# Transformer block: gated FFN, attention with spatial gating, second FFN, cache outputs

A Trainium2 kernel in Tile, and a series of changes to it. Each change is traced through the code, then its result is given.

The kernel runs a gated FFN, a mixer of attention and spatial gating, an output projection and a second gated FFN over 1056 token columns, with a layer norm after each FFN and after the output projection. Most matmul operands are split into a high and a low F32R part, and three products per pair accumulate in one of eight PSUM banks. For each FFN, `quarter` transposes 264 columns at a time into `xr` and `xq` tiles, and `sums` then forms the operand differences `T1` to `T4` in place in `xr` for the seven-product block scheme of `quad`. The norm ahead of the second FFN and the differences are generators in `self.bg`; `pump` advances only the first of them between matmuls, so tracing interleaves them with the matrix work. Data dependencies on tiles, and slot counts such as eight `f` slots in `xa` and seven in `xb`, order the engines.

## The inputs

The reference program's inputs, by name, type and shape:

~~~text
x_prompt: float32 [1, 1024, 1024]
x_sample: float32 [8, 4, 1024]
cache_k: float32 [1, 8, 1024, 8, 64]
cache_v: float32 [1, 8, 1024, 8, 64]
ffn1_w_in: float32 [1, 1024, 5632]
ffn1_w_out: float32 [1, 2816, 1024]
ln1_g: float32 [1, 1024]
ln1_b: float32 [1, 1024]
w_in: float32 [1, 1024, 2560]
sgu_w: float32 [1, 4, 128, 128]
sgu_b: float32 [1, 4, 128]
sgu_v_g: float32 [1, 512]
sgu_v_b: float32 [1, 512]
out_a_g: float32 [1, 512]
out_b_g: float32 [1, 512]
w_out: float32 [1, 1024, 1024]
ln2_g: float32 [1, 1024]
ln2_b: float32 [1, 1024]
ffn2_w_in: float32 [1, 1024, 5632]
ffn2_w_out: float32 [1, 2816, 1024]
ln3_g: float32 [1, 1024]
ln3_b: float32 [1, 1024]
~~~

## The kernel

This version passes the check below. Parts that the changes do not touch are left out, as marked.

~~~python
import math
from itertools import islice
from contextlib import ExitStack
import numpy as np
import concourse.bass as bass
import concourse.tile as tile
from concourse import mybir
F32 = mybir.dt.float32
F32R = mybir.dt.float32r
I32 = mybir.dt.int32
AF = mybir.ActivationFunctionType
OP = mybir.AluOpType
PS = bass.MemoryType.PSUM
ET = mybir.EngineType
DR = bass.MemoryType.DRAM
D = 1024
FF = 2816
NF = FF // 128
T = 1056
NP = 1024
NS = 32
CN = (384, 384, 288)
CS = (slice(0, 384), slice(384, 768), slice(768, 1056))
KT = 8
HB = 264
RB = 88
QS = tuple(slice(n * HB, (n + 1) * HB) for n in range(4))
PROD = (("X", "B11"), ("Y", "T2"), ("E", "T1"), ("F", "T3"), ("X", "B21"), ("E", "B22"), ("F", "T4"))
EPS = 1e-5
ALPHA = 2.0 ** 0.25
MAGIC = float(0x5F3759DF)
NEG = -1e30
def _count(d):
    return (((d >= 0) & (d <= 128)).astype(np.int64) + ((d >= 0) & (d <= 512) & (d % 4 == 0))
            + ((d >= 0) & (d <= 2048) & (d % 16 == 0)))
def _logn(n):
    return np.where(n > 0, np.log(np.maximum(n, 1)), NEG).astype(np.float32)
def _constants():
    p = np.arange(128)[:, None]
    c = np.arange(1024)[None, :]
    toep = _logn(_count(p - (c - 896)))
    row = np.arange(128)
    b4, t = row // 32, row % 4
    i = np.arange(128)
    old = np.concatenate([(i // 4) * 16 + i % 4, 512 + np.arange(512)])
    smask = np.full((2, 128, 672), NEG, np.float32)
    new = np.arange(32)
    for g in range(2):
# ... lines 49 to 51 left out
        smask[g, :, 640:] = _logn(np.where(own, _count(d), 0))
    hmask = (np.arange(8)[None, :] == ((row % 32) // 4)[:, None]).astype(np.float32)
    j = np.arange(128)
    tril = (j[:, None] <= j[None, :]).astype(np.float32)
# ... lines 56 to 61 left out
    def __init__(self, part):
        self.part = part
    def __getitem__(self, i):
        p, k, c = i
        if isinstance(k, slice):
            h = k.start // 2
            assert k.stop <= 2 * h + 2
            return self.part[h][p, k.start - 2 * h:k.stop - 2 * h, c]
        return self.part[k // 2][p, k % 2, c]
class Wide:
    def __init__(self):
        self.part = []
    def __getitem__(self, i):
        p, c = i
        h = c.start // 512
        assert c.stop <= 512 * h + 512
        return self.part[h][p, c.start - 512 * h:c.stop - 512 * h]
class Net:
    def __init__(self, tc, a):
        self.tc, self.nc, self.a = tc, tc.nc, a
        self.es = ExitStack()
    def pool(self, es, name, bufs=1, **kw):
        return es.enter_context(self.tc.tile_pool(name=name, bufs=bufs, **kw))
    banks = None
    cut = 4
    def bank(self, use="acc"):
        if self.banks:
            return self.psum.tile([128, 512], F32, name=use, tag=use, bufs=self.banks[use])
        return self.psum.tile([128, 512], F32, name="acc", tag="acc", bufs=8)
    def tmp(self):
        return self.tp.tile([128, T], F32, name="tmp", tag="tmp", bufs=self.tmp_bufs)
    @staticmethod
    def ctiles(c):
        return (128, 128, 128 if c < 2 else NS)
    def slot(self, pool, name, dt=F32R, shape=(128, 2, T)):
        return pool.tile(list(shape), dt, name=name, tag="f", bufs=8 if pool is self.xa else 7)
    def new_x(self):
        self.xh = Pairs([self.slot(self.xa, "xh") for _ in range(4)])
        self.xl = Pairs([self.slot(self.xa, "xl") for _ in range(4)])
    def stile(self, name="s"):
        return self.sp.tile([128, T], F32, name=name, tag="s", bufs=self.sbufs)
    def row(self):
        return self.stile("row")[:, :D]
    def sm(self, shape, tag, bufs=4, dt=F32):
        return self.small.tile(shape, dt, name=tag, tag=tag, bufs=bufs)
# ... lines 107 to 130 left out
    def loads_to(self, n):
        if self.held is not None:
            n = min(n, self.held)
        while self.nraw < min(n, len(self.raws)):
# ... lines 135 to 137 left out
            raw = pool.tile([128, 1024], F32, name="raw", tag="raw", bufs=bufs)
# ... lines 139 to 142 left out
    def hilo(self, src, key):
# ... lines 144 to 152 left out
        wh = pool.tile([128, 512], F32R, name="wh", tag="wh", bufs=bufs)
        wl = pool.tile([128, 512], F32R, name="wl", tag="wl", bufs=bufs)
# ... lines 155 to 160 left out
    def steps_to(self, n):
        nc = self.nc
        while self.nstep < min(n, len(self.steps)):
# ... lines 164 to 168 left out
            if so:
# ... lines 170 to 174 left out
                if s == 0:
                    s1 = self.fp.tile([128, 512], F32, name="wsum", tag="wsum", bufs=1) if c == 0 else self.s1t
# ... lines 177 to 189 left out
            if s == 0:
                self.ready[u] = []
                self.s1 = self.fp.tile([128, 512], F32, name="wsum", tag="wsum", bufs=1)[:]
# ... lines 193 to 202 left out
    def weight(self, key, ahead=1):
        u = self.nget
        assert self.units[u][0] == key, (self.units[u][0], key)
        self.nget += 1
        last = min(len(self.units) - 1, u + ahead)
        self.steps_to(self.step0[last] + 2)
        return self.ready.pop(u)
    def sums_of(self, key):
# ... lines 211 to 215 left out
        for n in range(7):
# ... lines 217 to 219 left out
            yield r if key[1] == "so" else r[0]
    def mm3(self, out, pairs, first=True, last=True):
        n = 3 * len(pairs)
        i = 0
# ... lines 224 to 227 left out
    def load_rows(self, n):
# ... lines 229 to 238 left out
        return src
    def quarter(self, n, rows, g=None, b=None):
        nc = self.nc
        j, h = divmod(n, 2)
        pool = self.xa if j else self.xb
        sh = (128, 2, 4, HB)
        if h == 0:
            self.xr[j] = [self.slot(pool, "xr", F32, sh) for _ in range(2)]
        for a in range(2):
            x = self.xq[j, a, h] = self.slot(pool, "xq", F32R, sh)
            raw = self.xr[j][a]
            for kk in range(4):
                k = 4 * a + kk
                p = self.bank()
                for r, t in enumerate(rows):
                    nc.tensor.transpose(p[:, r * RB:(r + 1) * RB], t[:RB, k * 128:(k + 1) * 128], self.ident[:RB, :RB])
                if g is None:
                    nc.scalar.activation(raw[:, h, kk], p[:, :HB], AF.Copy)
                else:
                    nc.scalar.activation(raw[:, h, kk], p[:, :HB], AF.Identity, scale=self.vec[:, g + k:g + k + 1],
                                         bias=self.vec[:, b + k:b + k + 1])
                if kk % 2:
                    ks = slice(kk - 1, kk + 1)
                    if g is None:
                        nc.vector.tensor_copy(x[:, 0, ks], raw[:, h, ks])
                    else:
                        nc.scalar.activation(x[:, 0, ks], raw[:, h, ks], AF.Copy)
                    nc.vector.tensor_sub(x[:, 1, ks], raw[:, h, ks], x[:, 0, ks].bitcast(F32))
                    yield
        for a in range(2):
            nc.sync.dma_start(self.zx[j][a][:, :, h], self.xr[j][a][:, h])
    def sums(self, j):
        nc = self.nc
        r1, r2 = self.xr[j]
        b11, b12, b21, b22 = r1[:, 0], r1[:, 1], r2[:, 0], r2[:, 1]
        for nm, a in (("B11", (0, 0)), ("B21", (1, 0)), ("B22", (1, 1))):
            self.xo[nm, j] = self.xq[(j, *a)]
        xa, xb = self.xa, self.xb
        for nm, dst, in0, in1, pool in (("T1", b11, b12, b11, xb), ("T3", b12, b22, b12, (xa, xb)[j]),
                                        ("T2", b22, b22, b11, (xb, xa)[j]), ("T4", b21, b21, b22, xa)):
            nc.vector.tensor_sub(dst, in0, in1)
            t = self.xo[nm, j] = self.slot(pool, "xo", F32R, (128, 2, 4, HB))
            nc.scalar.activation(t[:, 0], dst, AF.Copy)
            nc.vector.tensor_sub(t[:, 1], dst, t[:, 0].bitcast(F32))
            yield
    def back_gen(self, c, src, g, b):
        nc = self.nc
        cs = CS[c]
        for k in range(KT):
# ... lines 288 to 292 left out
            else:
                nc.scalar.activation(self.z[:, k, cs], p[:, :CN[c]], AF.Identity, scale=self.vec[:, g + k:g + k + 1],
                                     bias=self.vec[:, b + k:b + k + 1])
            if k % 2:
                ks = slice(k - 1, k + 1)
# ... lines 298 to 302 left out
                yield
    def to_rows(self, ps, t0, n, more=False):
        for k in range(KT):
            self.nc.tensor.matmul(ps[k // 4][:n, (k % 4) * 128:(k % 4 + 1) * 128], self.z[:, k, t0:t0 + n], self.ident[:],
                                  is_transpose=True, start=not more or k % 4 == 0, stop=not more)
    def moments(self, ps, n, fill=None):
        nc = self.nc
        st = self.sm([128, 2, 6], "st")
        mv = self.sm([128, 2], "mv")
        for i in range(2):
            nc.vector.bn_stats(st[:n, i], ps[i][:n])
        nc.vector.bn_aggr(mv[:n], st[:n])
        if fill is None:
            return mv, self.rsqrt1(mv[:n, 1:2], n)
        v, y, t = (self.sm([128, 1], "r1" + x, 6)[:n] for x in "vyt")
        nc.scalar.activation(y, mv[:n, 1:2], AF.Sqrt, bias=self.eps[:n])
        nc.vector.tensor_scalar(v, mv[:n, 1:2], EPS, -0.5, op0=OP.add, op1=OP.mult)
        fill(mv)
        nc.vector.reciprocal(y, y)
        nc.vector.tensor_scalar(t, y, v, y, op0=OP.mult, op1=OP.mult)
        nc.vector.tensor_scalar(y, t, 1.5, y, op0=OP.add, op1=OP.mult)
        return mv, y
    def rsqrt1(self, var, n):
        nc = self.nc
        v, y, t = (self.sm([128, 1], "r1" + x, 6)[:n] for x in "vyt")
        nc.vector.tensor_scalar(v, var, EPS, 0.5, op0=OP.add, op1=OP.mult)
        nc.vector.tensor_scalar(y.bitcast(I32), v.bitcast(I32), 1, None, op0=OP.logical_shift_right)
        nc.vector.tensor_scalar(y.bitcast(I32), y.bitcast(I32), -1.0, MAGIC - 2.0 ** 22 - 2.0 ** 31, op0=OP.mult, op1=OP.add)
        for _ in range(3):
            nc.vector.tensor_scalar(t, y, v, y, op0=OP.mult, op1=OP.mult)
            nc.vector.tensor_scalar(y, t, 1.5, y, op0=OP.subtract, op1=OP.mult)
        return y
    def norm_rows(self, ps, n, dst, fill=None):
        nc = self.nc
        mv, r = self.moments(ps, n, fill)
        nb = self.sm([128, 1], "nb")
        nc.vector.tensor_scalar(nb[:n], mv[:n, 0:1], -1.0, r, op0=OP.mult, op1=OP.mult)
        for i in range(2):
            nc.scalar.activation(dst[:n, i * 512:(i + 1) * 512], ps[i][:n], AF.Identity, scale=r, bias=nb[:n])
    def norm_groups(self, groups, n, g):
        nc = self.nc
        w = self.fp.tile([128, 6 * g], F32, name="grp", tag="grp", bufs=2)[:n]
        mv = w[:, :2 * g].rearrange("p (g a) -> p g a", a=2)
        v, y, t, nb = (w[:, (2 + i) * g:(3 + i) * g] for i in range(4))
        keep = []
        for i, ps in enumerate(groups):
            st = self.sm([128, 2, 6], "st")
            for h in range(2):
                nc.vector.bn_stats(st[:n, h], ps[h][:n])
            nc.vector.bn_aggr(mv[:, i], st[:n])
            keep.append(ps)
            yield
        nc.vector.tensor_scalar(v, mv[:, :, 1], EPS, 0.5, op0=OP.add, op1=OP.mult)
        nc.vector.tensor_scalar(y.bitcast(I32), v.bitcast(I32), 1, None, op0=OP.logical_shift_right)
        nc.vector.tensor_scalar(y.bitcast(I32), y.bitcast(I32), -1.0, MAGIC - 2.0 ** 22 - 2.0 ** 31, op0=OP.mult, op1=OP.add)
        for _ in range(3):
            nc.vector.tensor_mul(t, y, y)
            nc.vector.tensor_mul(t, t, v)
            nc.vector.scalar_tensor_tensor(y, t, 1.5, y, op0=OP.subtract, op1=OP.mult)
        nc.vector.scalar_tensor_tensor(nb, mv[:, :, 0], -1.0, y, op0=OP.mult, op1=OP.mult)
        rows = []
        for i, ps in enumerate(keep):
            rows.append(self.row())
            for h in range(2):
                nc.scalar.activation(rows[i][:n, h * 512:(h + 1) * 512], ps[h][:n], AF.Identity, scale=y[:, i:i + 1], bias=nb[:, i:i + 1])
        return rows
    lag, pace0, rowpace, pace2 = 3, 1.0, 1.0, 1.0
    def pump(self, n=1.0):
        self.due += n
        while self.due >= 1.0 and self.bg:
            self.due -= 1.0
            if next(self.bg[0], self) is self:
                self.bg.pop(0)
        if not self.bg:
            self.due = 0.0
    def drain(self):
        while self.bg:
            self.pump()
    def ffn_units(self, i):
        wi, wo = self.a[f"ffn{i}_w_in"][0], self.a[f"ffn{i}_w_out"][0]
        wi_r = wi.rearrange("(k p) c -> p k c", p=128)
        def col(f, up):
            return wi_r[:, :, up * FF + f * 128:up * FF + (f + 1) * 128]
        u = [((i, "in", f, up), [col(f, up)], 128) for up in range(2) for f in range(2)]
        u += [((i, "pair", q, up), [col(2 * q, up), col(2 * q + 1, up)], 128) for q in range(1, NF // 2) for up in range(2)]
        def out(f):
            return ((i, "out", f), [wo[f * 128:(f + 1) * 128]], None)
        def so(m, cs):
            return ((i, "so", m, cs), [wo[(4 * c + 2) * 128:(4 * c + 6) * 128, m * 256:(m + 1) * 256]
                                       .rearrange("(f p) c -> p f c", p=128) for c in cs], 256)
        return (u + [out(f) for p in self.PLAIN for f in (2 * p, 2 * p + 1)] + [so(*v) for v in self.VISITS]
                + [out(NF - 2), out(NF - 1)])
    PLAIN = (0, 9)
    VISITS = [(0, (0,)), (1, (0,)), (2, (0, 1)), (3, (0, 1)), (0, (1, 2)), (1, (1, 2)), (2, (2, 3)), (3, (2, 3)), (0, (3,)), (1, (3,))]
    fixed = {2: {ET.DVE, ET.Activation, ET.Pool}}
    def ffn(self, i, ready, last, started=None):
        nc = self.nc
        if True:
            gs = {}
            gd, gd2 = self.gd[i - 1], self.gd2[i - 1]
            raws, G = {}, {}
            plain = [f for p in self.PLAIN for f in (2 * p, 2 * p + 1)]
            def store(f, s):
                nc.sync.dma_start(gd[f][:], s[:])
            def first():
                s = [self.tmp(), self.tmp()]
                ws = {}
                for up, n in ((up, n) for up in range(2) for n in range(4)) if i == 1 else ((up, n) for n in range(4) for up in range(2)):
                    j, h = divmod(n, 2)
                    if up == 0:
                        ready(n)
                    for f in range(2):
                        if n == 0:
                            ws[up, f] = self.weight((i, "in", f, up), ahead=int(i == 2 and (not up or not f)))
                        wh, wl = ws[up, f]
                        p = self.bank()[:, :HB]
                        for k in range(KT):
                            if k % 2 == 0 and self.bg:
                                self.pump(self.pace)
                            x = self.xq[j, k // 4, h]
                            ks = slice(k * 128, (k + 1) * 128)
                            for q, (w, z) in enumerate(((wh, 0), (wh, 1), (wl, 0))):
                                nc.tensor.matmul(p, w[:, ks], x[:, z, k % 4], start=k == 0 and q == 0,
                                                 stop=k == KT - 1 and q == 2)
                        if up == 0:
                            nc.scalar.activation(s[f][:, QS[n]], p, AF.Silu)
                        else:
                            nc.vector.scalar_tensor_tensor(s[f][:, QS[n]], p, 0.5, s[f][:, QS[n]], op0=OP.mult, op1=OP.mult)
                        if n == 3 and (i == 2 or up):
                            self.steps_to(self.step0[self.nget] + min(7, 4 * up + 2 * f + 2))
                        if i == 1 and n == 3 and not up:
                            self.steps_to(self.step0[self.nget + f] + 2)
                self.drain()
                for f in range(2):
                    store(f, s[f])
            def quad(q):
                s = [self.stile(), self.stile()]
                for up in range(2):
                    B, u, c = {}, {}, {}
                    for n, (wh, wl) in enumerate(self.sums_of((i, "pair", q, up))):
                        nm, xo = PROD[n]
                        for j in range(2):
                            new = (nm, j) not in B
                            if new:
                                B[nm, j] = self.bank()[:, :HB]
                            p = B[nm, j]
                            x = self.xo[xo, j]
# ... lines 450 to 457 left out
                            if n == 0:
                                u[j] = self.fp.tile([128, 2, HB], F32, name="u", tag="u", bufs=3)
# ... lines 460 to 498 left out
            def stage(q, s):
                c, pp = divmod(q - 1, 2)
                (b11, b12), (b21, b22) = ([t[:].rearrange("p (j h t) -> p j h t", j=2, h=2)[:, :, h] for h in range(2)] for t in s)
                for n, dst, in0, in1 in ((0, b11, None, None), (4, b21, None, None), (5, b22, None, None), (2, b11, b12, b11),
# ... lines 503 to 505 left out
                    t = self.sp.tile([128, 2, 2, HB], F32R, name="gst", tag="s", bufs=self.sbufs)
# ... lines 507 to 511 left out
            def couple(c, n, pool):
# ... lines 513 to 518 left out
                for pp in range(2):
                    if n == 6 and pp == 1:
                        t = self.tp.tile([128, T], F32R, name="gc", tag="tmp", bufs=self.tmp_bufs)
                    else:
                        t = self.sp.tile([128, T], F32R, name="gc", tag="s", bufs=self.sbufs)
                    self.tc.keep_in_program_order(nc.sync.dma_start(t[:].bitcast(F32), gd2[c][n][:, pp]))
                    G[c, n].append(t[:])
            def second(c, n):
                couple(c, n, self.xb if n < 3 else None)
            def visit(v):
                m, cs = self.VISITS[v]
                B = {}
# ... lines 531 to 574 left out
            def gload(f):
                raws[f] = self.stile("graw")
                self.tc.keep_in_program_order(nc.sync.dma_start(raws[f][:], gd[f][:]))
            def gsplit(f, pool):
                g = gs[f] = self.slot(pool, "g")
                nc.scalar.activation(g[:, 0], raws[f][:], AF.Copy)
                nc.vector.tensor_sub(g[:, 1], raws[f][:], g[:, 0].bitcast(F32))
            def down_rows(p):
# ... lines 583 to 585 left out
                nxt = []
                after = last()
                def rows(n):
                    nxt.append([self.bank(), self.bank()])
                    self.to_rows(nxt[-1], *self.TT[n], True)
                rows(0)
                for n, (t0, cnt) in enumerate(self.TT):
                    if n + 1 < len(self.TT):
                        rows(n + 1)
                    ps = nxt.pop(0)
                    ts = slice(t0, t0 + cnt)
                    for h in range(2):
                        hs = slice(h * 512, (h + 1) * 512)
                        self.mm3(ps[h][:cnt], [((gs[f][:, 0, ts], gs[f][:, 1, ts]), (w[0][:, hs], w[1][:, hs]))
                                               for f, w in zip(fs, ws)], False)
                        if self.bg:
                            self.pump(self.pace * self.rowpace)
                    if prev:
# ... lines 604 to 606 left out
            def down(p):
# ... lines 608 to 616 left out
                for c in range(3):
                    cs = CS[c]
                    for m in range(8):
                        ms = slice(m * 128, (m + 1) * 128)
                        ps = self.bank()
                        self.mm3(ps[:, :CN[c]], [((w[0][:, ms], w[1][:, ms]), (gs[f][:, 0, cs], gs[f][:, 1, cs]))
                                              for f, w in zip(fs, ws)])
                        zz = self.z[:, m, cs]
                        if p == 0:
                            nc.vector.scalar_tensor_tensor(zz, zz, ALPHA, ps[:, :CN[c]], op0=OP.mult, op1=OP.add)
                        else:
                            nc.vector.tensor_add(zz, ps[:, :CN[c]], zz)
                        if self.bg:
                            self.pump(self.pace)
            first()
            if started:
                started()
            for q in range(1, NF // 2):
                quad(q)
                if q <= 8:
                    self.shift(8 * (i - 1) + q - 1)
            for p in self.PLAIN:
                down(p)
            second(1, 1)
            second(1, 2)
            self.u2 = self.slot(self.xa, "u2", F32)
            for v in range(len(self.VISITS)):
                visit(v)
            if i in self.fixed:
                with self.tc.manual_schedule(engines=self.fixed[i]):
                    down_rows(NF // 2 - 1)
            else:
                down_rows(NF // 2 - 1)
    def zload(self):
        self.z = Pairs([self.slot(self.xb, "z", F32) for _ in range(4)])
        for j in range(2):
            for q in range(4):
                self.tc.keep_in_program_order(self.nc.sync.dma_start(
                    self.z.part[q][:, :, j * 2 * HB:(j + 1) * 2 * HB],
                    self.zx[j][q // 2][:, 2 * (q % 2):2 * (q % 2) + 2].rearrange("p m h t -> p m (h t)")))
    def open_banks(self, split=None):
        if self.pes:
            self.pes.close()
        self.pes = ExitStack()
        self.psum = self.pool(self.pes, "psum", 8, space=PS)
        self.banks = split
    pes = None
    def setup(self):
# ... lines 665 to 673 left out
        self.ident = self.const.tile([128, 128], F32, name="ident")
        nc.sync.dma_start(self.ident[:], a["c_ident"])
        self.vec = self.const.tile([128, 44], F32, name="vec")
        self.eps = self.const.tile([128, 1], F32, name="eps")
        nc.gpsimd.memset(self.eps[:], EPS)
    def vectors(self):
        nc, a = self.nc, self.a
        st = self.const.tile([44, 128], F32, name="vecrows")
        self.V = {}
        r = 0
        for n in ("ln1_g", "ln1_b", "ln2_g", "ln2_b", "out_a_g", "out_b_g", "sgu_b"):
            src = a[n].rearrange("o (k p) -> (o k) p", p=128) if n != "sgu_b" else a[n][0]
            k = src.shape[0]
            self.tc.keep_in_program_order(nc.scalar.dma_start(st[r:r + k], src))
            self.V[n] = r
            r += k
        def turn():
            p = self.bank()
            nc.tensor.transpose(p[:, :r], st[:r], self.ident[:r, :r])
            nc.vector.tensor_copy(self.vec[:], p[:, :r])
        return turn
    def final_ln(self):
        nc, a = self.nc, self.a
        gbb = self.slot(self.xb, "gbb", F32)
# ... lines 698 to 700 left out
        def out(i, t):
            t0, n = self.TT[i]
            nc.sync.dma_start(a["out_y_p"][0, t0:t0 + n] if t0 < NP else a["out_y_s"].rearrange("b t d -> (b t) d"), t[:n])
        def after(i, ps):
            n = self.TT[i][1]
            t = self.row()
            def gains(mv):
                for h in range(2):
                    hs = slice(h * 512, (h + 1) * 512)
                    nc.vector.scalar_tensor_tensor(t[:n, hs], ps[h][:n], mv[:n, 0:1], gb[:n, hs], op0=OP.subtract, op1=OP.mult)
# ... lines 711 to 722 left out
        def tok(name, col, hf):
            for q in range(2):
                u.append((("tok", name, hf, q), [w[q * 512:(q + 1) * 512, col + hf * 256:col + (hf + 1) * 256]
                          .rearrange("(k p) c -> p k c", p=128)], 256))
        def qk(p):
            u.append((("q", p), [wr[:, :, p * 128:(p + 1) * 128]], 128))
            u.append((("k", p), [wr[:, :, 512 + p * 128:512 + (p + 1) * 128]], 128))
# ... lines 730 to 736 left out
    ORDER = [("qk", 0), ("v", 0), ("vb", 0), ("vb", 1), ("qk", 1), ("u", 0), ("u", 1), ("fin", 0), ("qk", 2), ("v", 1),
             ("qk", 3), ("swap", 0), ("wb", 0)]
    def out_units(self):
        w = self.a["w_out"][0].rearrange("(k p) c -> p k c", p=128)
        return [(("wo", i, c), [w[:, (4 if c < 0 else 0):(8 if c < 0 else 4), i * 256:(i + 1) * 256]], 256)
                for c in (-1, 0) for i in range(4)]
    def out_part(self, m, w, k0, ps, cs):
        wh, wl = w
        o = [k * 256 + (m % 2) * 128 for k in range(4)]
        self.mm3(ps, [((wh[:, o[k]:o[k] + 128], wl[:, o[k]:o[k] + 128]), (self.xh[:, k0 + k, cs], self.xl[:, k0 + k, cs]))
                      for k in range(4)])
# ... lines 748 to 751 left out
        def load(m):
            o = self.tmp()
            for c in range(3):
                nc.sync.dma_start(o[:, CS[c]], self.zd[c][:, m])
            ld.append(o)
# ... lines 757 to 770 left out
    TT = [(n * 128, 128) for n in range(8)] + [(NP, NS)]
# ... lines 772 to 786 left out
    def gating(self):
# ... lines 788 to 790 left out
        vb = gp.tile([128, 9, 512], F32, name="vb")
        gv = gp.tile([128, 512], F32, name="gv")
        bv = gp.tile([128, 512], F32, name="bv")
        wt = gp.tile([128, 4, 128], F32, name="wt")
        wbd = gp.tile([32, 4, 32], F32, name="wbd")
        sb = gp.tile([32, 4], F32, name="sb")
        w4 = gp.tile([4, 4, 4], F32, name="w4")
        tril = gp.tile([128, 128], F32, name="tril")
        ss = gp.tile([128, 9], F32, name="ss")
        sbg = self.vec[:, self.V["sgu_b"]:self.V["sgu_b"] + 4]
        def first():
            nc.sync.dma_start(gv[:], a["sgu_v_g"].to_broadcast([128, 512]))
            nc.sync.dma_start(bv[:], a["sgu_v_b"].to_broadcast([128, 512]))
            wg = vb[:, 0].rearrange("p (g j) -> p g j", g=4)
            nc.sync.dma_start(wg, a["sgu_w"][0].rearrange("g i j -> i g j"))
            nc.sync.dma_start(tril[:], a["c_tril"])
            p = self.bank()
            for g in range(4):
                nc.tensor.transpose(p[:, g * 128:(g + 1) * 128], wg[:, g], self.ident[:])
            nc.vector.tensor_mul(wt[:], p[:].rearrange("p (g i) -> p g i", g=4), tril[:, None, :].to_broadcast([128, 4, 128]))
            nc.vector.tensor_copy(w4[:], wt[:4, :, :4])
            nc.gpsimd.memset(wbd[:], 0.0)
            for b in range(8):
                nc.sync.dma_start(wbd[b * 4:b * 4 + 4, :, b * 4:b * 4 + 4], w4[:])
                nc.sync.dma_start(sb[b * 4:b * 4 + 4, :], a["sgu_b"][0, :, 0:4].rearrange("g t -> t g"))
            nc.gpsimd.memset(ss[:], 1.0)
            yield 0.5
        def vproj(hf):
            def ev(n, cnt, p):
                nc.scalar.activation(vb[:cnt, n, hf * 256:(hf + 1) * 256], p[:cnt, :256], AF.Copy)
                if hf == 1:
                    norm(n, cnt)
# ... lines 823 to 846 left out
        def uproj(hf):
# ... lines 848 to 856 left out
            yield from self.tok_proj("u", hf, ev)
        def scale(n0):
            v = ss[:, n0:n0 + 3]
            nc.vector.tensor_scalar(v, v, 1.0 / 512, EPS, op0=OP.mult, op1=OP.add)
# ... lines 861 to 879 left out
    def values(self, hf, vs, vd):
        nc, a = self.nc, self.a
        def ev(n, cnt, p):
# ... lines 883 to 888 left out
            t = self.ap.tile([128, 256], F32, name="vo", tag="vo", bufs=2)
# ... lines 890 to 892 left out
        yield from self.tok_proj("v", hf, ev)
    def new_rows(self, out, rows, src, cols, last):
        self.nc.sync.dma_start(rows[:, cols], src)
        if last:
            self.nc.sync.dma_start(self.a[out][0, :, NP - 4:].rearrange("b t h d -> b t (h d)"),
                                   rows[:].rearrange("(b t) c -> b t c", t=4))
    def value_pair(self, p, vd):
# ... lines 900 to 904 left out
        for h in range(2):
            v = self.ap.tile([128, 8, 128], F32R, name="vhl", tag="vhl", bufs=3)
# ... lines 907 to 910 left out
    def qk_pair(self, p, out):
# ... lines 912 to 932 left out
        for nm in ("q", "k"):
            f = fs[nm]
            if nm == "q":
                nc.gpsimd.tensor_copy(self.qs[:, p], f[:, NP:])
                qq = []
                for s in range(2):
                    r = slice(64 * s, 64 * s + 64)
                    o = slice(64 - 64 * s, 128 - 64 * s)
                    h = self.ap.tile([128, NP], F32R, name="qh", tag="qh", bufs=self.qb)
                    l = self.ap.tile([128, NP], F32R, name="ql", tag="ql", bufs=self.qb)
# ... lines 943 to 947 left out
            else:
                nc.gpsimd.tensor_copy(self.ks[:, p], f[:, NP:])
                for s in range(2):
                    r = slice(64 * s, 64 * s + 64)
                    o = slice(64 - 64 * s, 128 - 64 * s)
                    kk = self.ap.tile([128, NP], F32R, name="kk", tag="kk", bufs=self.qb)
# ... lines 954 to 957 left out
    def key_rows(self, p, f):
# ... lines 959 to 970 left out
        t = self.ap.tile([32, 128], F32, name="ksn", tag="ksn", bufs=1)
# ... lines 972 to 974 left out
    def attention(self, heads, vd, od, need, late):
        nc = self.nc
        P, V, O = {}, {}, {}
        def scores(h, j):
# ... lines 979 to 983 left out
            for i in (2 * j, 2 * j + 1):
                nk = (i + 1) * 128
                pt = self.ap.tile([128, 256 * (j + 1)], F32, name="ps", tag=f"ps{j}", bufs=2)
# ... lines 987 to 1008 left out
        def pv():
# ... lines 1010 to 1020 left out
            if j == 0 and s == 0:
                O[p] = self.ap.tile([128, NP], F32, name="oa", tag="oa", bufs=1)
            oa = O[p]
            t = self.ap.tile([64, 256], F32, name="oadd", tag="oadd", bufs=1)
# ... lines 1025 to 1030 left out
        def values(h, j):
            for m in range(j + 1):
# ... lines 1033 to 1039 left out
                hi = self.ap.tile([128, 2, 256], F32R, name="ph", tag="ph", bufs=self.depth + 1)
                lo = self.ap.tile([128, 2, 256], F32R, name="pl", tag="pl", bufs=self.depth + 1)
# ... lines 1042 to 1064 left out
    def sample_pool(self):
# ... lines 1066 to 1068 left out
        hm = sp.tile([128, 8], F32, name="hm")
        nc.scalar.dma_start(hm[:], self.a["c_hmask"])
        od = sp.tile([128, 2, 64], F32, name="od")
        nc.gpsimd.memset(od[:], 0.0)
        return es, sp, hm, od
    def samples(self, p, sp, hm, od):
# ... lines 1075 to 1077 left out
        qbd = sp.tile([128, 8, 8, 4], F32, name="qbd", tag="qbd", bufs=1)
# ... lines 1079 to 1084 left out
        def window(dst, src, b):
            nc.sync.dma_start(dst[:, 0], src[b, 0:512, pc].rearrange("(e s) c -> e s c", s=16)[:, 0:4])
            nc.sync.dma_start(dst[:, 1:], src[b, 512:, pc].rearrange("(n q) c -> q n c", q=128))
        for G in range(2):
            kT = sp.tile([128, 4, 640], F32, name="kv", tag="kv", bufs=1)
            for b in range(4):
                kn = sp.tile([128, 5, 128], F32, name="kn", tag="kn", bufs=3)
# ... lines 1092 to 1105 left out
            pt = sp.tile([128, 672], F32, name="pt", tag="pt", bufs=1)
# ... lines 1107 to 1118 left out
            v = sp.tile([128, 4, 5, 128], F32, name="kv", tag="kv", bufs=1)
# ... lines 1120 to 1122 left out
            pT = sp.tile([128, 6, 128], F32, name="pT", tag="pT", bufs=1)
# ... lines 1124 to 1144 left out
            om = sp.tile([128, 2, 64], F32, name="om", tag="om", bufs=1)
# ... lines 1146 to 1160 left out
    def mixer(self, od, first):
        nc, a = self.nc, self.a
        with ExitStack() as es:
            ap = self.ap = self.pool(es, "att")
            self.qb = 2
            toep = self.toep = ap.tile([128, 1024], F32, name="toep")
            nc.sync.dma_start(toep[:], a["c_toep"])
            self.zero = ap.tile([128, 128], F32, name="zero")
            nc.gpsimd.memset(self.zero[:], 0.0)
            heads = self.heads
            self.os = ap.tile([128, 4, NS], F32, name="os")
            self.qs = ap.tile([128, 4, NS], F32, name="qs")
            self.ks = ap.tile([128, 4, NS], F32, name="ks")
            self.vs = ap.tile([NS, 512], F32, name="vs")
# ... lines 1175 to 1177 left out
            def beside(gen):
                for n, cost in enumerate(gen):
                    yield cost
                    if n == 3 and self.kp:
                        yield from self.kp
                        self.kp = None
# ... lines 1184 to 1217 left out
            def need(step):
                while step not in done:
                    next(fill)
            def late(j, oa):
                if j == 0:
                    for _ in side:
                        pass
                    need(("swap", 0))
                    self.norm = self.mix_norm(od, self.pool(self.rms, "rms", side="right"))
                self.norm(j, oa)
# ... lines 1228 to 1244 left out
    def older(self):
        for e in self.rest:
            e[0] -= 1
        while self.rest and self.rest[0][0] <= 0:
            self.chunk(self.rest.pop(0)[1])
# ... lines 1250 to 1262 left out
    def run(self):
        nc, a = self.nc, self.a
        with self.es:
# ... lines 1266 to 1269 left out
            od = [dp.tile([128, NP], F32, name=f"od{q}") for q in range(3)]
            self.obT = [dp.tile([128, T], F32, name=f"obT{q}") for q in range(4)]
            self.vd = [dp.tile([NP, 256], F32, name=f"vd{q}") for q in range(2)]
            zd = self.zd = [dp.tile([128, KT, CN[c]], F32, name=f"zd{c}") for c in range(3)]
            self.zb = [dp.tile([128, T], F32, name=f"zb{m}") for m in range(KT)]
            self.rms = ExitStack()
            self.nk = dp.tile([NS, 512], F32, name="nk")
            self.nv = dp.tile([NS, 512], F32, name="nv")
            self.gd = [[dp.tile([128, T], F32, name=f"gd{i}_{f}") for f in range(NF)] for i in range(2)]
            self.gd2 = [[[dp.tile([128, 2, T], F32, name=f"gc{i}_{c}_{n}") for n in range(7)] for c in range(4)] for i in range(2)]
            zxs = [[[dp.tile([128, 4, 2, HB], F32, name=f"zx{i}_{j}_{a}") for a in range(2)] for j in range(2)] for i in range(2)]
            with ExitStack() as es:
# ... lines 1282 to 1288 left out
                turn, src = [], []
                def ready(n):
                    for _ in self.quarter(n, rows[n]):
                        pass
                    if n == 1:
                        turn.append(self.vectors())
                    if n == 2:
                        turn[0]()
                    if n < 2:
                        rows[n + 2] = self.load_rows(n + 2)
                    if n == 1:
                        self.held = None
                        self.loads_to(4)
                    if n % 2:
                        self.bg.append(self.sums(n // 2))
                def back(c, rows):
                    for _ in range(self.lag):
                        yield
# ... lines 1307 to 1311 left out
                def after(n, ps):
                    t = self.row()
                    self.norm_rows(ps, self.TT[n][1], t, lambda mv: None)
                    src.append((t, self.TT[n][1]))
                    if n % 3 == 2:
                        self.bg.append(back(n // 3, src[-3:]))
                self.ffn(1, ready, lambda: after)
                self.heads = {p: [] for p in range(4)}
                first = self.qk_pair(0, self.heads[0])
                for _ in range(16):
                    next(first)
                self.drain()
                self.fp = None
            with self.tc.manual_schedule(engines=self.fixmix) if self.fixmix else ExitStack():
                self.mixer([t[:] for t in od], first)
            self.rms.close()
            with ExitStack() as es:
                self.open_banks()
                self.xb = self.pool(es, "xb2", reuse_waits="tile")
                self.fp = self.pool(es, "f2", reuse_waits="tile")
                self.sp, self.sbufs = self.fp, 7
                self.zx = zxs[1]
                self.wo = []
                z0 = [self.slot(self.xb, "za", F32, (128, 4, 2 * HB)) for _ in range(2)]
                z1 = [self.stile("zb") for _ in range(4)]
                def zz(j, m):
                    if j == 0:
                        return z0[m // 4][:, m % 4]
                    return z1[m // 2][:, (m % 2) * 2 * HB:(m % 2 + 1) * 2 * HB]
                for j in range(2):
                    for m in range(KT):
                        nc.sync.dma_start(zz(j, m), self.zb[m][:, j * 2 * HB:(j + 1) * 2 * HB])
                ends = []
                def ln2(n):
                    j, h = divmod(n, 2)
                    rows = []
                    for r in range(3):
                        ps = [self.bank(), self.bank()]
                        t0 = h * HB + r * RB
                        for k in range(KT):
                            nc.tensor.matmul(ps[k // 4][:RB, (k % 4) * 128:(k % 4 + 1) * 128], zz(j, k)[:, t0:t0 + RB],
                                             self.ident[:], is_transpose=True, start=True, stop=True)
                        rows.append(self.row())
                        self.norm_rows(ps, RB, rows[-1], lambda mv: None)
                        yield
                    for _ in range(self.lag):
                        yield
                    yield from self.quarter(n, rows, self.V["ln2_g"], self.V["ln2_b"])
                    ends.append(n)
                def turn(n):
                    j, h = divmod(n, 2)
                    for r in range(3):
                        ps = [self.bank(), self.bank()]
                        t0 = h * HB + r * RB
                        for k in range(KT):
                            nc.tensor.matmul(ps[k // 4][:RB, (k % 4) * 128:(k % 4 + 1) * 128], zz(j, k)[:, t0:t0 + RB],
                                             self.ident[:], is_transpose=True, start=True, stop=True)
                        yield ps
                def late(n, lag):
                    for _ in range(lag):
                        yield
                    yield from self.quarter(n, rows2[n], self.V["ln2_g"], self.V["ln2_b"])
                    ends.append(n)
                def groups(n):
                    rows2[n] = yield from self.norm_groups(turn(n), RB, 3)
                rows2 = {}
                for n in range(3):
                    self.project_out(n, zz)
                    if n < 2:
                        self.bg.append(ln2(n))
                fixed = self.tc.manual_schedule(engines={ET.DVE})
                fixed.__enter__()
                s0 = self.sums(0)
                self.bg += [groups(2), islice(s0, 2), late(2, 4), groups(3), s0, late(3, 3), self.sums(1)]
                self.project_out(3, zz)
                def ready(n):
                    while n not in ends:
                        self.pump()
                self.ffn(2, ready, self.final_ln, lambda: fixed.__exit__(None, None, None))
                self.drain()
                self.pes.close()
    def project_out(self, n, zz):
        nc = self.nc
        j, h = divmod(n, 2)
        for m in range(8):
            if n == 0 and m % 2 == 0:
                self.wo.append(self.weight(("wo", m // 2, 0), ahead=int(m < 6)))
            ps = self.bank()[:, :HB]
            self.out_part(m, self.wo[m // 2], 0, ps, QS[n])
            z = zz(j, m)[:, h * HB:(h + 1) * HB]
            nc.vector.tensor_add(z, ps, z)
            if n == 3 and m % 2:
                self.steps_to(self.step0[self.nget] + m + 1)
            if self.bg:
                self.pump(self.pace * self.pace2)
    def shift(self, n):
        b, kv = divmod(n, 2)
        src, dst = (("cache_k", "out_ksmp"), ("cache_v", "out_vsmp"))[kv]
        self.tc.keep_in_program_order(self.nc.sync.dma_start(self.a[dst][0, b, 0:NP - 4], self.a[src][0, b, 4:NP]))
    def mix_norm(self, od, op):
        nc, a = self.nc, self.a
        ones = op.tile([128, 128], F32, name="ones")
        nc.gpsimd.memset(ones[:], 1.0)
        oaT = op.tile([128, 4, T], F32, name="oaT")
# ... lines 1416 to 1418 left out
        def chunk(c):
            cs = CS[c]
            b = self.bank()
            for q in range(4):
                sq = op.tile([128, CN[0]], F32, name="sq", tag="sq", bufs=2)[:, :CN[c]]
                nc.scalar.activation(sq[:], oaT[:, q, cs], AF.Square)
                nc.tensor.matmul(b[:, :CN[c]], ones[:], sq[:], start=q == 0, stop=q == 3)
            v, y, t = (op.tile([128, 384], F32, name="r" + x, tag="r" + x, bufs=1)[:, :CN[c]] for x in "vyt")
            nc.scalar.activation(y, b[:, :CN[c]], AF.Sqrt, scale=1.0 / 512, bias=self.eps[:])
            nc.vector.tensor_scalar(v, b[:, :CN[c]], -0.5 / 512, -0.5 * EPS, op0=OP.mult, op1=OP.add)
            nc.vector.reciprocal(y, y)
            nc.vector.tensor_tensor(t, y, y, op=OP.mult)
            nc.vector.tensor_tensor(t, t, v, op=OP.mult)
            nc.vector.scalar_tensor_tensor(y, t, 1.5, y, op0=OP.add, op1=OP.mult)
            for q in range(4):
                g = self.V["out_a_g"] + q
# ... lines 1435 to 1438 left out
        def norm(j, oa):
            js = slice(j * 256, (j + 1) * 256)
            nc.gpsimd.tensor_scalar(oaT[:, 3, js], oa[:, js], 1.0, 0.0, op0=OP.mult, op1=OP.add)
            if j > 0:
                self.rest.append([self.slack, j - 1])
        self.chunk = chunk
        return norm
_INS = ["x_prompt", "x_sample", "cache_k", "cache_v", "ffn1_w_in", "ffn1_w_out", "ln1_g", "ln1_b", "w_in", "sgu_w", "sgu_b",
        "sgu_v_g", "sgu_v_b", "out_a_g", "out_b_g", "w_out", "ln2_g", "ln2_b", "ffn2_w_in", "ffn2_w_out", "ln3_g", "ln3_b"]
_OUTS = [("out_y_p", (1, 1024, 1024)), ("out_y_s", (8, 4, 1024)), ("out_kp", (1, 1, 1024, 8, 64)), ("out_vp", (1, 1, 1024, 8, 64)),
         ("out_ksmp", (1, 8, 1024, 8, 64)), ("out_vsmp", (1, 8, 1024, 8, 64)), ("out_vn", (1, 8, 4, 512))]
def kernel(**inputs):
# ... lines 1451 to 1455 left out
    aps = {n: nc.dram_tensor(n, x.shape, mybir.dt.from_np(x.dtype), kind="ExternalInput").ap() for n, x in arrays.items()}
    aps.update({n: nc.dram_tensor(n, sh, F32, kind="ExternalOutput").ap() for n, sh in _OUTS})
# ... lines 1458 to 1462 left out
~~~

## The check

Each version is built for the chip and then run in the instruction-level simulator with its race detector on. The run must end, and the outputs must be finite and agree with the reference within bounds. A version can fail by a data race (a PSUM bank conflict among them), a semaphore race, a deadlock, NaN or inf, wrong values, a read of memory that it has not written, or a refusal by the build. The simulator fills memory that was never written with NaN and refuses most reads of bytes that still belong to an earlier tile. Tile gives a tile its slot at its first write; tiles of one tag take their slots in the order in which the code first writes them, while other ready work may be reordered; a deadlock over slots is found when the kernel is built.

## Change 1, to the kernel above

~~~diff
--- before.py
+++ after.py
@@ -1,5 +1,4 @@
 import math
-from itertools import islice
 from contextlib import ExitStack
 import numpy as np
 import concourse.bass as bass
@@ -395,7 +394,7 @@
     PLAIN = (0, 9)
     VISITS = [(0, (0,)), (1, (0,)), (2, (0, 1)), (3, (0, 1)), (0, (1, 2)), (1, (1, 2)), (2, (2, 3)), (3, (2, 3)), (0, (3,)), (1, (3,))]
     fixed = {2: {ET.DVE, ET.Activation, ET.Pool}}
-    def ffn(self, i, ready, last, started=None):
+    def ffn(self, i, ready, last):
         nc = self.nc
         if True:
             gs = {}
@@ -629,8 +628,6 @@
                         if self.bg:
                             self.pump(self.pace)
             first()
-            if started:
-                started()
             for q in range(1, NF // 2):
                 quad(q)
                 if q <= 8:
@@ -1358,36 +1355,15 @@
                         yield
                     yield from self.quarter(n, rows, self.V["ln2_g"], self.V["ln2_b"])
                     ends.append(n)
-                def turn(n):
-                    j, h = divmod(n, 2)
-                    for r in range(3):
-                        ps = [self.bank(), self.bank()]
-                        t0 = h * HB + r * RB
-                        for k in range(KT):
-                            nc.tensor.matmul(ps[k // 4][:RB, (k % 4) * 128:(k % 4 + 1) * 128], zz(j, k)[:, t0:t0 + RB],
-                                             self.ident[:], is_transpose=True, start=True, stop=True)
-                        yield ps
-                def late(n, lag):
-                    for _ in range(lag):
-                        yield
-                    yield from self.quarter(n, rows2[n], self.V["ln2_g"], self.V["ln2_b"])
-                    ends.append(n)
-                def groups(n):
-                    rows2[n] = yield from self.norm_groups(turn(n), RB, 3)
-                rows2 = {}
-                for n in range(3):
+                for n in range(4):
                     self.project_out(n, zz)
-                    if n < 2:
-                        self.bg.append(ln2(n))
-                fixed = self.tc.manual_schedule(engines={ET.DVE})
-                fixed.__enter__()
-                s0 = self.sums(0)
-                self.bg += [groups(2), islice(s0, 2), late(2, 4), groups(3), s0, late(3, 3), self.sums(1)]
-                self.project_out(3, zz)
+                    self.bg.append(ln2(n))
                 def ready(n):
                     while n not in ends:
                         self.pump()
-                self.ffn(2, ready, self.final_ln, lambda: fixed.__exit__(None, None, None))
+                    if n == 3:
+                        self.bg += [self.sums(0), self.sums(1)]
+                self.ffn(2, ready, self.final_ln)
                 self.drain()
                 self.pes.close()
     def project_out(self, n, zz):
~~~

The change drops the `manual_schedule` of DVE and the `groups`/`late` path, so that all four quarters go through `ln2` and `sums(0)` and `sums(1)` are queued in `ready(3)`. Two things are to be checked: whether every `self.xo` entry is filled before `quad` reads it, and whether each `f` slot that `quarter` and `sums` take in `xa` and `xb` is released by work not waiting on it.

`sums(j)` stores `B11`, `B21` and `B22` from `xq[j, 0, 0]`, `xq[j, 1, 0]` and `xq[j, 1, 1]`, then one `T` tile before each of four yields. `first` calls `ready(n)` only where `up == 0`, so `ready(3)` runs once, and its loop ends after `ln2(3)` has traced the last half of `xr[1]`. The two generators queued there are exhausted by the time `self.drain()` returns, before `quad(1)`. All 14 `xo` entries, seven names of `PROD` times two, are filled.

In `xb`, `za` 2, `xr` 2, `xq` 4, then `T1`, `T2` of j=0 and `T1`, `T3` of j=1 make 12 first writes over 7 slots. Five releases serve them: both `za` after `ln2(1)`'s transposes, `xq[0, 0, 1]` after `first`'s n=1 matmuls, `r1` after `T2`'s opening `tensor_sub`, `r2` after `T4`. In `xa`, the eight `xh`/`xl` slots, none read as such after `project_out(3)`, take six j=1 tiles and `T3`, `T4` of j=0. `T2` and `T4` of j=1 follow `r1` of `xr[1]` and `xq[1, 0, 1]`. No releasing operation waits on the tile it admits.

Verdict: it passes the check.

Result: the version passed the check.

## Change 2, to the kernel above

~~~diff
--- before.py
+++ after.py
@@ -1379,7 +1379,7 @@
                     self.project_out(n, zz)
                     if n < 2:
                         self.bg.append(ln2(n))
-                fixed = self.tc.manual_schedule(engines={ET.DVE})
+                fixed = ExitStack()
                 fixed.__enter__()
                 s0 = self.sums(0)
                 self.bg += [groups(2), islice(s0, 2), late(2, 4), groups(3), s0, late(3, 3), self.sums(1)]
@@ -1387,7 +1387,9 @@
                 def ready(n):
                     while n not in ends:
                         self.pump()
-                self.ffn(2, ready, self.final_ln, lambda: fixed.__exit__(None, None, None))
+                    if n == 3:
+                        self.bg += [self.sums(0), self.sums(1)]
+                self.ffn(2, ready, self.final_ln)
                 self.drain()
                 self.pes.close()
     def project_out(self, n, zz):
~~~

The change replaces the `manual_schedule` of DVE by an empty `ExitStack`, drops the `started` callback, and makes `ready(3)` append `sums(0)` and `sums(1)` to `self.bg`. Two things are to be checked: whether `sums` forms its in-place differences exactly once from the original halves of each `self.xr[j]`, and whether the `f` slots its `xo` tiles take are released by work not waiting on them.

The line `self.bg += [groups(2), islice(s0, 2), late(2, 4), groups(3), s0, late(3, 3), self.sums(1)]` stays. `pump` advances only `self.bg[0]`, so when `late(3, 3)` puts 3 into `ends`, `s0` has made all four differences of `xr[0]`; the old `sums(1)` is still queued. `ready(3)` then appends a fresh `sums(0)` and `sums(1)`, and both are finished by the time `self.drain()` returns, before `quad(1)`.

The first pass leaves `b11` = T1 = B12−B11, `b12` = T3 = B22−B12, `b22` = T2 = B22−T1 and `b21` = T4 = B21−T2. The second pass starts from these. It gives `b11` = T3−T1, `b12` = T2−T3 = B11, `b22` = T2−(T3−T1) = B12 and `b21` = T4−B12, and rebinds all four `xo` names for each `j`.

The eight extra `f` tiles find slots: a first-pass `T` tile has no reader after its own `tensor_sub`, as `quad` has not begun. The empty `ExitStack` needs no exit. The build completes, but `quad` multiplies B12 where `PROD` names `T2` and B11 where it names `T3`, so both `out_y` outputs are wrong.

Verdict: it gives wrong values.

Result: the version gave wrong values.

~~~text
output 0 (1, 1024, 1024): relative error 1.341e+00 (under 2e-2 is asked for); farthest at (0, 846, 471): -124.38683319091797 for 128.071044921875
output 1 (8, 4, 1024): relative error 1.390e+00 (under 2e-2 is asked for); farthest at (1, 1, 763): 99.47972106933594 for -127.60955047607422
output 2 (1, 1, 1024, 8, 64): relative error 4.782e-07 (under 2e-2 is asked for); farthest at (0, 0, 272, 3, 0): -12.926965713500977 for -12.926983833312988
output 3 (1, 1, 1024, 8, 64): relative error 4.781e-07 (under 2e-2 is asked for); farthest at (0, 0, 217, 6, 21): -17.182981491088867 for -17.183000564575195
output 4 (1, 8, 1024, 8, 64): relative error 1.392e-07 (under 2e-2 is asked for); farthest at (0, 3, 1023, 6, 29): 13.107834815979004 for 13.10784912109375
[cut]
~~~

## Change 3, to the kernel above

~~~diff
--- before.py
+++ after.py
@@ -339,8 +339,9 @@
         nc.vector.tensor_scalar(nb[:n], mv[:n, 0:1], -1.0, r, op0=OP.mult, op1=OP.mult)
         for i in range(2):
             nc.scalar.activation(dst[:n, i * 512:(i + 1) * 512], ps[i][:n], AF.Identity, scale=r, bias=nb[:n])
-    def norm_groups(self, groups, n, g):
-        nc = self.nc
+    def norm_groups(self, groups, n, rows):
+        nc = self.nc
+        g = len(rows)
         w = self.fp.tile([128, 6 * g], F32, name="grp", tag="grp", bufs=2)[:n]
         mv = w[:, :2 * g].rearrange("p (g a) -> p g a", a=2)
         v, y, t, nb = (w[:, (2 + i) * g:(3 + i) * g] for i in range(4))
@@ -360,12 +361,9 @@
             nc.vector.tensor_mul(t, t, v)
             nc.vector.scalar_tensor_tensor(y, t, 1.5, y, op0=OP.subtract, op1=OP.mult)
         nc.vector.scalar_tensor_tensor(nb, mv[:, :, 0], -1.0, y, op0=OP.mult, op1=OP.mult)
-        rows = []
         for i, ps in enumerate(keep):
-            rows.append(self.row())
             for h in range(2):
                 nc.scalar.activation(rows[i][:n, h * 512:(h + 1) * 512], ps[h][:n], AF.Identity, scale=y[:, i:i + 1], bias=nb[:, i:i + 1])
-        return rows
     lag, pace0, rowpace, pace2 = 3, 1.0, 1.0, 1.0
     def pump(self, n=1.0):
         self.due += n
@@ -1373,13 +1371,14 @@
                     yield from self.quarter(n, rows2[n], self.V["ln2_g"], self.V["ln2_b"])
                     ends.append(n)
                 def groups(n):
-                    rows2[n] = yield from self.norm_groups(turn(n), RB, 3)
+                    rows2[n] = [self.row() for _ in range(3)]
+                    yield from self.norm_groups(turn(n), RB, rows2[n])
                 rows2 = {}
                 for n in range(3):
                     self.project_out(n, zz)
                     if n < 2:
                         self.bg.append(ln2(n))
-                fixed = self.tc.manual_schedule(engines={ET.DVE})
+                fixed = ExitStack()
                 fixed.__enter__()
                 s0 = self.sums(0)
                 self.bg += [groups(2), islice(s0, 2), late(2, 4), groups(3), s0, late(3, 3), self.sums(1)]
~~~

The change has `groups` make its three row tiles up front and pass them to `norm_groups`, and replaces the `manual_schedule` of DVE by an empty `ExitStack`. Two things are to be checked: whether the tiles in `rows2[n]` are written in full before `quarter` transposes them, and whether the `s` and `f` slot waits can all be met when DVE work may be reordered.

`row()` is 1024 columns wide. `norm_groups` writes `rows[i][:n, h * 512:(h + 1) * 512]` for three `i` and two `h` with n = 88; `quarter` transposes `t[:RB, k * 128:(k + 1) * 128]` for eight `k`, the same 88 by 1024. `groups(n)` stands ahead of `late(n)` in `self.bg`, so the six activations are traced first, and read-after-write edges hold the transposes behind them.

A slot is taken at first write, so the early `row()` calls hold nothing. Of seven `s` slots, four are `zb`; `rows2[2]` takes the three freed by `quarter(1)`'s transposes, `rows2[3]` can take the three freed by `late(2, 4)`'s. In `xb`, the first writes beyond seven reuse both `za`, `xq[0, 0, 1]` after `first`'s n=1 matmuls, and `xr[0]`'s two tiles after `T2`'s subtraction and `T4`. In `xa`, ten follow `xh`/`xl`: eight in slots whose last `xh`/`xl` reads are over by the end of `project_out(3)`, two after `r1` of `xr[1]` and `xq[1, 0, 1]`.

`norm_groups` still yields three times, so the traced order within each tag stands. The empty `ExitStack` only removes order edges on DVE, which closes no circle.

Verdict: it passes the check.

Result: the version passed the check.
